# A change to a kernel

A Trainium2 kernel in raw Bass for eight cores. Each change is traced through the code before it is run; then its result is given, and at the end why.

## The inputs

From the reference program:

~~~python
D_MODEL = 1024
BATCH = 1
SEQ = 1024
DEPTH = 1
HEAD_DIM = D_MODEL // 16
ATTN_HEADS = 8
ATTN_KV_HEADS = 2
ATTN_GROUP = ATTN_HEADS // ATTN_KV_HEADS
ATTN_WIDTH = ATTN_HEADS * HEAD_DIM
KV_WIDTH = ATTN_KV_HEADS * HEAD_DIM
WINDOW = 128
BLOCK = 128
ROPE_THETA = 10000.0
POOL_WINDOWS = (2, 4, 8, 16)
POOL_GROUPS = 4
POOL_WIDTH = D_MODEL - ATTN_WIDTH
POOL_CH = POOL_WIDTH // POOL_GROUPS
MIX_WIDTH = ATTN_WIDTH + POOL_WIDTH
IN_WIDTH = ATTN_WIDTH + 2 * KV_WIDTH + POOL_WIDTH
PEER_HEADS = 8
PEER_N_KEYS = 128
PEER_N_EXPERTS = PEER_N_KEYS * PEER_N_KEYS
PEER_TOPK = 16
PEER_QDIM = 256
PEER_HALF = PEER_QDIM // 2
PEER_CHUNK = 128
DEEPNORM_ALPHA = (2.0 * DEPTH) ** 0.25
DEEPNORM_BETA = (8.0 * DEPTH) ** -0.25
LN_EPS = 1e-5
kernel_name = "hybrid_swa_sink_pool_peer_deepnorm_adaln"
_drawn_inputs = setup_inputs
def setup_inputs(seed: int = 0) -> dict:
    key = jax.random.key(seed)
    ks = jax.random.split(key, 20)
    def nrm(k, shape, s):
        return jax.random.normal(k, shape, jnp.float32) * s
    col_scale = jnp.concatenate([
        jnp.ones((ATTN_WIDTH + KV_WIDTH,), jnp.float32),
        jnp.full((KV_WIDTH + POOL_WIDTH,), DEEPNORM_BETA, jnp.float32)])
    return {
        "x": nrm(ks[0], (BATCH, SEQ, D_MODEL), 1.0),
        "c": nrm(ks[1], (BATCH, D_MODEL), 1.0),
        "w_ada": nrm(ks[2], (DEPTH, D_MODEL, 6 * D_MODEL), 0.1 * D_MODEL ** -0.5),
        "b_ada": nrm(ks[3], (DEPTH, 6 * D_MODEL), 0.02),
        "w_in": nrm(ks[4], (DEPTH, D_MODEL, IN_WIDTH), D_MODEL ** -0.5) * col_scale,
        "attn_sinks": nrm(ks[5], (DEPTH, ATTN_HEADS), 1.0),
        "w_pool": nrm(ks[6], (DEPTH, POOL_GROUPS, POOL_CH, POOL_CH), POOL_CH ** -0.5),
        "pool_scale": 1.0 + nrm(ks[7], (DEPTH, POOL_WIDTH), 0.02),
        "w_out": nrm(ks[8], (DEPTH, MIX_WIDTH, D_MODEL), DEEPNORM_BETA * MIX_WIDTH ** -0.5),
        "ln1_g": 1.0 + nrm(ks[9], (DEPTH, D_MODEL), 0.02),
        "ln1_b": nrm(ks[10], (DEPTH, D_MODEL), 0.02),
        "w_pq": nrm(ks[11], (DEPTH, D_MODEL, PEER_HEADS * PEER_QDIM), D_MODEL ** -0.5),
        "peer_k1": nrm(ks[12], (DEPTH, PEER_N_KEYS, PEER_HALF), PEER_HALF ** -0.5),
        "peer_k2": nrm(ks[13], (DEPTH, PEER_N_KEYS, PEER_HALF), PEER_HALF ** -0.5),
        "peer_u": nrm(ks[14], (DEPTH, PEER_N_EXPERTS, D_MODEL), D_MODEL ** -0.5),
        "peer_v": nrm(ks[15], (DEPTH, PEER_N_EXPERTS, D_MODEL), DEEPNORM_BETA),
        "ln2_g": 1.0 + nrm(ks[16], (DEPTH, D_MODEL), 0.02),
        "ln2_b": nrm(ks[17], (DEPTH, D_MODEL), 0.02),
    }
def setup_inputs(seed=0):
    import zlib
    import numpy as np
    out = dict(_drawn_inputs(seed))
    spreads = {}
    factors = {'attn_sinks': 8.0, 'pool_scale': 3.447, 'ln2_g': 2.86, 'ln2_b': 2.874}
    for name, (base, spread) in spreads.items():
        noise = np.random.default_rng([zlib.crc32(name.encode()), seed]).standard_normal(out[name].shape)
        drawn = base * np.exp(spread * noise) if base else spread * noise
        out[name] = __import__('jax').numpy.asarray(drawn.astype(out[name].dtype))
    for name, factor in factors.items():
        out[name] = (out[name] * factor).astype(out[name].dtype)
    return out
~~~

## The kernel

This version passes the check below. Parts that the changes do not touch are left out, as marked.

~~~python
from contextlib import ExitStack
import concourse.bass as bass
from concourse import mybir
ALU = mybir.AluOpType
ACT = mybir.ActivationFunctionType
AX = mybir.AxisListType
F32 = mybir.dt.float32
U32 = mybir.dt.uint32
CORES = 8
P = 128
D = 1024
DC = D // P
NB = 512
HD = 64
HALF = HD // 2
HEADS, KV_HEADS = 8, 2
QW, KVW = HEADS * HD, KV_HEADS * HD
ROTATED = HEADS + KV_HEADS
POOLS = (2, 4, 8, 16)
PG = len(POOLS)
PW = D - QW
QKV_W = QW + 2 * KVW
IN_W = QKV_W + PW
PEER_HEADS, KEYS, TOPK = 8, 128, 16
HALF_Q = 128
STEPS = PEER_HEADS * TOPK
FIRST = 2
ALPHA = 2.0 ** 0.25
EPS = 1e-5
NEG = -1e30
LOWEST = -3.0e38
RECTS = ((0, 2, 16), (2, 5, 5), (5, 8, 2), (8, 16, 1))
CAND = sum((a1 - a0) * w for a0, a1, w in RECTS)
SHIFT1, SCALE1, GATE1, SHIFT2, SCALE2, GATE2 = range(6)
KIND_ORDER = (SCALE1, SHIFT1, GATE1, SCALE2, SHIFT2, GATE2)
PIECE_J = 2
PIECES = DC // PIECE_J
ROWS = ("ln1_g", "ln1_b", "ln2_g", "ln2_b", GATE1, SCALE2, SHIFT2, GATE2)
ROW = {name: n for n, name in enumerate(ROWS)}
C_IDENT = 0
C_COUNT = C_IDENT + P
C_WIDTH = C_COUNT + CAND
M_MASK = 0
M_BAND = M_MASK + 2 * P
M_COS = M_BAND + PG * 2 * P
M_SIN = M_COS + 2 * HALF
M_WIDTH = M_SIN + 2 * HALF
PREV, OWN = 0, 1
OUT_PARTS = (slice(0, 5 * P), slice(5 * P, D))
SLOT = 2 * D
TILE = P // 2
PAIRED = 120
FOLD_AT = PAIRED + 4
HOT = 16
PER_SLOT = 2
HOT_SLOTS = HOT // PER_SLOT
RING = 15
NORM_AT = 105
UP, PICK, DOWN, MOD = "up", "pick", "down", "modulation"
UP_AFTER = (7, 7, 13, 19, 23, 29, 33, 39)
DOWN_AFTER = tuple(k | 1 for k in range(103, 103 + 2 * HOT_SLOTS, 2))
MOD_AFTER = (59, 65, 71, 77)
GATE_AT = MOD_AFTER[-1] + 3
EARLY_ROUTES, SECOND_ROUTE = 2, 3
ROUTE_AFTER = dict(zip(range(EARLY_ROUTES, PEER_HEADS), (8, 16, 24, 32, 40, 48)))
SOFT_AFTER = {21: (2, 3), 37: (4, 5), 52: (6, 7)}
SHARE_AFTER = {23: (2, 3), 39: (4, 5), 54: (6, 7)}
HALVES_AFTER, TURN_AT, SPREAD_FROM = 54, 55, 57
PAIRS_BY_QUERY = {7: 4}
PICKS_BY_QUERY = 2 * sum(PAIRS_BY_QUERY.values())
SOFT_BY_QUERY = {3: 0}
GELU_AT = UP_AFTER[-1] + 3
BATCH, GROUP = 4, 32
BATCHES, GROUPS, PER_GROUP = P // BATCH, P // GROUP, GROUP // BATCH
ROW_BUFS = 6
WEIGHT_LAG = 3
COLD = float(KEYS * KEYS)
def ring_order():
    order = [(UP, n) for n, k in enumerate(UP_AFTER) if k < 0]
    for k in range(STEPS):
        order.append((PICK, k))
        order += [(UP, n) for n, after in enumerate(UP_AFTER) if after == k]
        order += [(DOWN, n) for n, after in enumerate(DOWN_AFTER) if after == k]
        order += [(MOD, n) for n, after in enumerate(MOD_AFTER) if after == k]
    return order
ORDER = ring_order()
TURN = {event: n for n, event in enumerate(ORDER)}
def spread_after(b):
    return SPREAD_FROM + 1 * b // 1
def arrived(turn):
    return 16 * sum({PICK: 1, MOD: 0}.get(ORDER[n][0], PER_SLOT) for n in range(turn % RING, turn + 1, RING))
def on_vector(kind, n):
    return kind in (SCALE1, SHIFT1, GATE1, SCALE2) or (kind == SHIFT2 and n < PIECES - 1)
def pieces_used(kind, n):
    order = [(k, m) for k in KIND_ORDER for m in range(PIECES) if on_vector(k, m) == on_vector(kind, n)]
    return order.index((kind, n)) + 1
class Chain:
    def __init__(self, eng, sem):
        self.eng, self.sem, self.n = eng, sem, 0
    def step(self, ins):
        ins.then_inc(self.sem, 1)
        self.n += 1
    def wait(self):
        self.eng.wait_ge(self.sem, self.n)
    def link(self, ins):
        self.step(ins)
        self.wait()
def build(nc, d):
    with ExitStack() as ctx:
        sb = lambda n, s, t=F32: ctx.enter_context(nc.sbuf_tensor(n, s, t))
        sem = lambda n: ctx.enter_context(nc.semaphore(n))
        spare = sb("spare", [P, SLOT])
        early, win = sb("early", [P, 4 * SLOT]), sb("w_in_then_mix_then_wpq", [P, 5 * SLOT])
# ... lines 114 to 123 left out
        wpq = [s.rearrange("p (j n) -> p j n", j=DC) for s in (*ada_slot[0:3], *in_slot)]
        slots = [ada_slot[3], early[:, 3 * SLOT:4 * SLOT], *out_slot[0:2], spare[:, :], *ada_slot[0:3], *out_slot[2:4], *in_slot]
        hot_w = early[:, 0:HOT * P].rearrange("p (c t) -> p c t", c=HOT)
        uT = early[:, HOT * P:HOT * P + 2 * D].rearrange("p (b j e) -> p b j e", b=2, j=DC)
        one_col = early[:, HOT * P:HOT * P + 2 * GROUP * HOT].rearrange("p (b t c) -> p b t c", b=2, t=GROUP)
        ln2 = early[:, HOT * P:HOT * P + 2 * D].rearrange("p (a n) -> p a n", a=2)
        one_row = early[:, HOT * P + D:3 * SLOT].rearrange("p (b t e) -> p b t e", b=ROW_BUFS, t=BATCH)
        at = [0]
        def mix_buffer(width):
            at[0] += width
            return win[:, at[0] - width:at[0]]
        s_all = mix_buffer(HEADS * 2 * P).rearrange("p (h k) -> p h k", h=HEADS)
        rot_a, rot_b, qk = (mix_buffer((ROTATED + KV_HEADS) * HD) for _ in range(3))
# ... lines 137 to 139 left out
        at[0] = DC * QKV_W
# ... lines 141 to 144 left out
        const, mix_const = sb("const", [P, C_WIDTH]), sb("mix_const", [P, M_WIDTH])
        ident, count = const[:, C_IDENT:C_IDENT + P], const[:, C_COUNT:C_COUNT + CAND]
# ... lines 147 to 150 left out
        x, z, h2 = sb("x", [P, D]), sb("z", [P, D]), sb("h2", [P, D])
        h2T, keysT = sb("h2T", [P, DC, P]), sb("keysT", [P, 2, KEYS])
        sink, small, w_pool, pool_col = sb("sink", [P, HEADS]), sb("small", [P, 5, HEADS]), sb("w_pool", [P, PG, P]), sb("pool_col", [P, PG])
        stats, mv, rstd, power = sb("stats", [P, 2, 2, 6]), sb("mean_var", [P, 2, 2]), sb("rstd", [P, 2, 2]), sb("power", [P, 1])
        peer_qT, score = sb("peer_qT", [P, 2, 2, P]), sb("score", [P, PEER_HEADS, 2, KEYS])
# ... lines 156 to 162 left out
        hid, act_u, weight, diag = sb("hid", [P, STEPS]), sb("act_u", [P, STEPS]), sb("weight", [P, STEPS]), sb("diag", [P, 4, P])
        tile_diag = diag[:, :, :].rearrange("p b (c t) -> p (b c) t", c=2)
# ... lines 165 to 168 left out
        turn_keys, square, key_of_rank, before = (z[:, n * P:(n + 1) * P] for n in range(4))
        junk = z[:, 4 * P:5 * P]
        is_hot = mix_const[:, 0:TOPK * HOT].rearrange("p (k c) -> p k c", k=TOPK)
        shares = mix_const[:, 512:640]
        by_pick = mix_const[:, 640:1024].rearrange("p (a t) -> p a t", a=3)
        half_u, half_f = sb("half_u", [P, 2, P], U32), mix_const[:, 1024:1280].rearrange("p (a k) -> p a k", a=2)
        ident_tile, paired = sb("ident_tile", [P, TILE]), score[:, :, :, :].rearrange("p h a k -> p (h a k)")
        ps = ctx.enter_context(nc.psum_tensor("ps", [P, 8 * NB], F32))
        bank = lambda b, n=1: ps[:, b * NB:(b + n) * NB]
        c_in, head_in, b_in, xT_in, mix_in = sem("c_in"), sem("head_in"), sem("b_in"), sem("xT_in"), sem("mix_in")
        keys_in, w_out_in, out_stored = sem("keys_in"), sem("w_out_in"), sem("out_stored")
        w_qkv_in, w_pin_in = [sem(f"w_qkv_in{n}") for n in range(PIECES)], sem("w_pin_in")
        ada_in = [sem(f"ada_in{n}") for n in range(PIECES)]
        wpq_in = [sem(f"wpq_in{h}") for h in range(PEER_HEADS)]
# ... lines 183 to 194 left out
        y_done, mixb_ready, pv_done, mixa_ready = sem("y_done"), sem("mixb_ready"), sem("pv_done"), sem("mixa_ready")
        gate_done, gate_ready, scale2_done, shift2_done = sem("gate_done"), sem("gate_ready"), sem("scale2_done"), sem("shift2_done")
        out_done, var_ready, rstd_ready, h2_ready = sem("out_done"), sem("var_ready"), sem("rstd_ready"), sem("h2_ready")
        h2_turned, h2T_ready, x1_ready = sem("h2_turned"), sem("h2T_ready"), sem("x1_ready")
        q_done, qT_ready, key_scores_done, score_ready = sem("q_done"), sem("qT_ready"), sem("key_scores_done"), sem("score_ready")
        top_ready, soft_done, route_ready, gates_ready = sem("top_ready"), sem("soft_done"), sem("route_ready"), sem("gates_ready")
        hid_ready, gelu_done, weight_ready, diag_ready = sem("hid_ready"), sem("gelu_done"), sem("weight_ready"), sem("diag_ready")
        spare_clear = sem("spare_clear")
        by_pick_taken = sem("by_pick_taken")
        late_row_copied = sem("late_row_copied")
        gate2_in = [sem(f"gate2_in{n}") for n in range(PIECES)]
        slot_free, out_ready = sem("slot_free"), sem("out_ready")
        square_ready, norms_done, rank_ready, hot_keys_done, up_ready = sem("square_ready"), sem("norms_done"), sem("rank_ready"), sem("hot_keys_done"), sem("up_ready")
        u_turned, uT_ready, hot_hid_done, hot_gelu_done = sem("u_turned"), sem("uT_ready"), sem("hot_hid_done"), sem("hot_gelu_done")
        halves_ready, by_pick_turned, row_ones_ready = sem("halves_ready"), sem("by_pick_turned"), sem("row_ones_ready")
        spread_done, hot_w_ready, down_ready = sem("spread_done"), sem("hot_w_ready"), sem("down_ready")
        tile_ready, paired_copied = sem("tile_ready"), sem("paired_copied")
# ... lines 212 to 214 left out
        def _(sp):
            def load_kind(kind, first=0, end=PIECES):
                for n in range(first, end):
                    if kind != KIND_ORDER[0]:
                        before = KIND_ORDER[KIND_ORDER.index(kind) - 1]
                        sp.wait_ge(ada_by_dve if on_vector(before, n) else ada_by_pe, pieces_used(before, n))
                    sp.dma_start(wada[:, n, :, :], d["w_ada"][kind, n]).then_inc(ada_in[n], 16)
            sp.dma_start(c_col[:, :], d["c"]).then_inc(c_in, 16)
# ... lines 223 to 268 left out
            def root(n):
                pool.wait_ge(var_ready, n + 1)
                nc.gpsimd.tensor_tensor(rstd[:, n, 0:1], rstd[:, n, 1:2], power[:, :], ALU.pow).then_inc(rstd_ready, 1)
# ... lines 272 to 288 left out
            def gather_hot(turn, n, index):
                slot = slot_of(turn)
                for c in range(PER_SLOT):
                    pool.indirect_dma_start(slots[slot][:, c * D:(c + 1) * D], None, by_half,
                                            bass.IndirectOffsetOnAxis(ap=index[:, n * PER_SLOT + c:n * PER_SLOT + c + 1], axis=0),
                                            bounds_check=2 * KEYS * KEYS - 1, oob_is_err=False).then_inc(uv_in[slot], 16)
            def gather_pick(turn, k):
                if k % TOPK in (0, FIRST):
                    pool.wait_ge(route_ready, 2 * (k // TOPK) + (1 if k % TOPK == 0 else 2))
                slot = slot_of(turn)
                if k == STEPS - 1:
                    for part, landed in ((0, uv_in[slot]), (1, last_v_in)):
                        pool.indirect_dma_start(slots[slot][:, part * D:(part + 1) * D], None, by_half,
                                                bass.IndirectOffsetOnAxis(ap=last_u[:, part:part + 1], axis=0),
                                                bounds_check=2 * KEYS * KEYS - 1, oob_is_err=False).then_inc(landed, 16)
                else:
                    pool.indirect_dma_start(slots[slot], None, d["uv"], bass.IndirectOffsetOnAxis(ap=expert_u[:, k:k + 1], axis=0),
                                            bounds_check=KEYS * KEYS - 1, oob_is_err=False).then_inc(uv_in[slot], 16)
# ... lines 307 to 323 left out
        def _(act):
# ... lines 325 to 329 left out
            def norm_row(n):
                act.wait_ge(row_done, n + 1)
                copy(ln1[:, n, :], bank(4 + 2 * n, 2)).then_inc(row_copied, 1)
# ... lines 333 to 342 left out
            act.wait_ge(pool_in_done, 1)
            copy(pin[:, OWN, :], bank(2)).then_inc(pin_ready, 1)
            for r in range(2):
                act.wait_ge(negm_ready, r + 1)
# ... lines 347 to 349 left out
            for r in range(2):
# ... lines 351 to 355 left out
                if r == 0:
                    act.wait_ge(pool_in_done, 2)
                    copy(pin[:, PREV, :], bank(4)).then_inc(pin_ready, 1)
            for n in range(4):
                if n == 2:
                    act.wait_ge(pooled_done, 1)
                    copy(pooledT[:, :], bank(4)).then_inc(pooledT_ready, 1)
                act.wait_ge(pT_done, n + 1)
                copy(pT[:, 4 * n:4 * n + 4, :], bank(2 + n % 2).rearrange("p (j t) -> p j t", t=P)).then_inc(pT_ready, 1)
            act.wait_ge(pv_done, 1)
            copy(mixT[:, 0:4, :], bank(4).rearrange("p (j t) -> p j t", t=P)).then_inc(mixa_ready, 1)
            act.wait_ge(gate_done, 1)
            copy(gate[:, :], bank(6, 2)).then_inc(gate_ready, 1)
            for n in range(2):
                act.wait_ge(h2_turned, n + 1)
                copy(h2T[:, 4 * n:4 * n + 4, :], bank(4 + n).rearrange("p (j t) -> p j t", t=P)).then_inc(h2T_ready, 1)
            def copy_query(h):
                act.wait_ge(q_done, h + 1)
                if h >= 2:
                    act.wait_ge(key_scores_done, h - 1)
                copy(peer_qT[:, h % 2, :, :], bank(2 + h % 2)[:, 0:2 * P].rearrange("p (a t) -> p a t", a=2)).then_inc(qT_ready, 1)
            def copy_score(h):
                act.wait_ge(key_scores_done, h + 1)
                copy(score[:, h, :, :], bank(h % 2)[:, 0:2 * KEYS].rearrange("p (a k) -> p a k", a=2)).then_inc(score_ready, 1)
            def softmax(h):
                act.wait_ge(top_ready, h + 1)
                nc.scalar.activation(soft[:, h, :], soft[:, h, :], ACT.Exp, accum_out=soft_sum[:, h, 0:1]).then_inc(soft_done, 1)
            def weights(k):
                act.wait_ge(hid_ready, k + 1)
                nc.scalar.activation(act_u[:, k:k + 1], hid[:, k:k + 1], ACT.Gelu).then_inc(gelu_done, 1)
                act.wait_ge(gelu_done, k + 1)
                if k % TOPK == 0:
                    act.wait_ge(gates_ready, k // TOPK + 1)
                copy(weight[:, k:k + 1], act_u[:, k:k + 1], gates[:, k:k + 1]).then_inc(weight_ready, 1)
                act.wait_ge(weight_ready, k + 1)
                behind = 8 if k < PAIRED else 4
                if k >= behind:
                    act.wait_ge(slot_free, TURN[PICK, k - behind] + 1)
                if k < PAIRED:
                    copy(tile_diag[:, k % 8, :], ident_tile[:, :], weight[:, k:k + 1]).then_inc(diag_ready, 1)
                else:
                    copy(diag[:, k % 4, :], ident, weight[:, k:k + 1]).then_inc(diag_ready, 1)
            def turned_rows(c):
                act.wait_ge(u_turned, c + 1)
                if c >= 2:
                    act.wait_ge(hot_hid_done, c - 1)
                copy(uT[:, c % 2, :, :], bank(0, 2).rearrange("p (j e) -> p j e", j=DC)).then_inc(uT_ready, 1)
            def late_norm_row(n):
                act.wait_ge(row_done, 3 + n)
                copy(ln2[:, n, :], bank(0, 2)).then_inc(late_row_copied, 1)
            def hot_gelu(g):
                act.wait_ge(hot_hid_done, 4 * g + 4)
                nc.scalar.activation(hot_w[:, 4 * g:4 * g + 4, :], bank(2 + g % 2).rearrange("p (c t) -> p c t", c=4), ACT.Gelu).then_inc(hot_gelu_done, 1)
# ... lines 409 to 411 left out
            for h in range(1, PEER_HEADS):
# ... lines 413 to 417 left out
                for _ in range(2 * PAIRS_BY_QUERY.get(h, 0)):
                    if picks == 0:
                        act.wait_ge(tile_ready, 1)
                    weights(picks)
                    if picks == SECOND_ROUTE:
# ... lines 423 to 426 left out
            for what, n in ORDER:
                if what == UP:
                    for c in range(n * PER_SLOT, (n + 1) * PER_SLOT):
                        turned_rows(c)
                        if c % 4 == 0 and c > 0:
                            hot_gelu(c // 4 - 1)
                elif what == PICK:
                    if n >= PICKS_BY_QUERY:
                        weights(n)
                    if n == GELU_AT:
                        hot_gelu(HOT // 4 - 1)
                    for h in SOFT_AFTER.get(n, ()):
                        softmax(h)
                    if n == GATE_AT:
                        act.wait_ge(gate_done, 2)
                        copy(gate[:, :], bank(0, 2)).then_inc(gate_ready, 1)
                    for m in range(2):
                        if n == NORM_AT + 4 * m + 1:
                            late_norm_row(m)
                    if n == PAIRED + 1:
                        act.wait_ge(slot_free, TURN[PICK, PAIRED - 1] + 1)
                        for half in range(2):
                            copy(paired[:, half * D:(half + 1) * D], bank(4 + 2 * half, 2)).then_inc(paired_copied, 1)
        @block.tensor
        def _(pe):
            mm = nc.tensor.matmul
            def bias_row(b, half, row, start):
                return mm(bank(b + half), pick_row[:, row, :], rows[:, half * NB:(half + 1) * NB], start=start, stop=True)
            def add_piece(b, kind, n, start, stop):
                pe.wait_ge(ada_in[n], 16 * (KIND_ORDER.index(kind) + 1))
                for j in range(PIECE_J):
                    for half in range(2):
                        last = mm(bank(b + half), c_rep[:, n * PIECE_J + j, :], wada[:, n, j, half * NB:(half + 1) * NB],
                                  start=(start and j == 0), stop=(stop and j == PIECE_J - 1))
                last.then_inc(ada_by_pe, 1)
            def summed_rows(b, kind, acc, pieces=PIECES):
                pe.wait_ge(ada_by_dve, pieces_used(kind, pieces - 1))
                for half in range(2):
                    last = mm(bank(b + half), ones[:, :], acc[:, half * NB:(half + 1) * NB], start=(pieces == PIECES), stop=True)
                return last
            pe.wait_ge(set_up, 2)
            pe.wait_ge(rep_ready, 2)
            def norm_row(n):
                for half in range(2):
                    last = bias_row(4 + 2 * n if n < 2 else 0, half, n, True)
                last.then_inc(row_done, 1)
# ... lines 473 to 484 left out
            def project(j0, j1, w, *parts):
                for j in range(j0, j1):
                    for b, block_of, src, width in parts:
                        last = mm(bank(b)[:, 0:width], hT[:, j, block_of * P:(block_of + 1) * P], w[:, j, src:src + width],
                                  start=(j == 0), stop=(j == DC - 1))
                return last
# ... lines 491 to 513 left out
            def turn_probs(n):
                pe.wait_ge(probs_ready, n // 2 + 1)
                if n >= 2:
                    pe.wait_ge(pT_ready, n - 1)
                for i in range(4):
                    hd, b = 2 * n + i // 2, i % 2
                    last = nc.tensor.transpose(bank(2 + n % 2)[:, i * P:(i + 1) * P], s_all[:, hd, b * P:(b + 1) * P], ident)
                last.then_inc(pT_done, 1)
# ... lines 522 to 536 left out
            def project_out(js, start):
                for j in js:
                    for half in range(2):
                        last = mm(bank(half), mixT[:, j, :], w_out[:, j, half * NB:(half + 1) * NB], start=(start and j == js[0]), stop=(not start and j == js[-1]))
                return last
# ... lines 542 to 569 left out
            def queries(h):
                e = h % 2
                pe.wait_ge(wpq_in[h], 16)
                if h == 0:
                    pe.wait_ge(h2T_ready, 2)
                if h >= 2:
                    pe.wait_ge(qT_ready, h - 1)
                for a in range(2):
                    for j in range(DC):
                        last = mm(bank(2 + e)[:, a * P:(a + 1) * P], wpq[h][:, j, a * HALF_Q:(a + 1) * HALF_Q], h2T[:, j, :],
                                  start=(j == 0), stop=(j == DC - 1))
                last.then_inc(q_done, 1)
            def key_scores(h):
                e = h % 2
                pe.wait_ge(qT_ready, h + 1)
                if h >= 2:
                    pe.wait_ge(score_ready, h - 1)
                for a in range(2):
                    last = mm(bank(e)[:, a * KEYS:(a + 1) * KEYS], peer_qT[:, e, a, :], keysT[:, a, :], start=True, stop=True)
                last.then_inc(key_scores_done, 1)
            def add_half(k, half):
                slot = slots[TURN[PICK, k] % RING]
                return mm(bank(2 + half), diag[:, k % 4, :], slot[:, D + half * NB:D + (half + 1) * NB], start=False, stop=(k == STEPS - 1))
            def add_expert(k):
                pe.wait_ge(diag_ready, k + 1)
                add_half(k, 0)
                add_half(k, 1).then_inc(slot_free, 1)
            def add_pair(k):
                pe.wait_ge(diag_ready, k + 2)
                for half in range(2):
                    for c in range(2):
                        slot, cols = slots[TURN[PICK, k + c] % RING], slice(c * TILE, (c + 1) * TILE)
                        for r in range(2):
                            rows_r = slice(r * TILE, (r + 1) * TILE)
                            last = mm(bank(4 + 2 * r + half)[cols, :], tile_diag[rows_r, (k + c) % 8, :], slot[rows_r, D + half * NB:D + (half + 1) * NB],
                                      start=(k == 0), stop=(k == PAIRED - 2))
                        if half == 1:
                            last.then_inc(slot_free, 1)
            def fold_pairs():
                pe.wait_ge(paired_copied, 2)
                for half in range(2):
                    for r in range(2):
                        mm(bank(2 + half)[r * TILE:(r + 1) * TILE, :], ident_tile[:, :], paired[:, r * D + half * NB:r * D + (half + 1) * NB], start=False, stop=False)
            def turn_rows(c):
                turn = TURN[UP, c // PER_SLOT]
                pe.wait_ge(uv_in[turn % RING], arrived(turn))
                if c == 0:
                    pe.wait_ge(score_ready, PEER_HEADS)
                else:
                    pe.wait_ge(uT_ready, c)
                u = slots[turn % RING][:, (c % PER_SLOT) * D:(c % PER_SLOT + 1) * D]
                for j in range(DC):
                    last = nc.tensor.transpose(bank(0, 2)[:, j * P:(j + 1) * P], u[:, j * P:(j + 1) * P], ident)
                last.then_inc(u_turned, 1)
            def hot_hidden(c):
                pe.wait_ge(uT_ready, c + 1)
                if c >= 8 and c % 4 == 0:
                    pe.wait_ge(hot_gelu_done, c // 4 - 1)
                for j in range(DC):
                    last = mm(bank(2 + c // 4 % 2)[:, (c % 4) * P:(c % 4 + 1) * P], uT[:, c % 2, j, :], h2T[:, j, :], start=(j == 0), stop=(j == DC - 1))
                    if c % PER_SLOT == 0 and j == 0:
                        last.then_inc(slot_free, 1)
                last.then_inc(hot_hid_done, 1)
            def turn_by_pick():
                pe.wait_ge(uT_ready, HOT)
                pe.wait_ge(halves_ready, 1)
                for a, src in enumerate((half_f[:, 0, :], half_f[:, 1, :], shares)):
                    last = nc.tensor.transpose(bank(0)[:, a * P:(a + 1) * P], src, ident)
                last.then_inc(by_pick_turned, 1)
            def spread(b):
                g = b * BATCH // GROUP
                pe.wait_ge(row_ones_ready, b + 1)
                if b == 0:
                    pe.wait_ge(hot_gelu_done, HOT // 4)
                if b % PER_GROUP == 0 and g >= 2:
                    pe.wait_ge(hot_w_ready, g - 1)
                for t in range(b * BATCH, (b + 1) * BATCH):
                    last = mm(bank(2 + g % 2)[:, (t % GROUP) * HOT:(t % GROUP + 1) * HOT], one_row[:, b % ROW_BUFS, t % BATCH, :], one_col[:, g % 2, t % GROUP, :],
                              start=True, stop=True)
                last.then_inc(spread_done, 1)
            def add_hot(n):
                turn = TURN[DOWN, n]
                if n == 0:
                    pe.wait_ge(hot_w_ready, GROUPS)
                pe.wait_ge(uv_in[turn % RING], arrived(turn))
                for c in range(n * PER_SLOT, (n + 1) * PER_SLOT):
                    v_rows = slots[turn % RING][:, (c % PER_SLOT) * D:(c % PER_SLOT + 1) * D]
                    for half in range(2):
                        last = mm(bank(2 + half), hot_w[:, c, :], v_rows[:, half * NB:(half + 1) * NB], start=(c == 0), stop=False)
                last.then_inc(slot_free, 1)
            def add_modulation(n):
                turn = TURN[MOD, n]
                if n == 0:
                    pe.wait_ge(by_pick_taken, 1)
                pe.wait_ge(gate2_in[n], 16)
                for j in range(PIECE_J):
                    for half in range(2):
                        last = mm(bank(half), c_rep[:, n * PIECE_J + j, :], slots[turn % RING][:, j * D + half * NB:j * D + (half + 1) * NB],
                                  start=(n == 0 and j == 0), stop=False)
                last.then_inc(slot_free, 1)
                if n == PIECES - 1:
                    bias_row(0, 0, ROW[GATE2], False)
                    bias_row(0, 1, ROW[GATE2], False).then_inc(gate_done, 1)
# ... lines 673 to 685 left out
            for what, n in ORDER[:-2]:
# ... lines 687 to 692 left out
                        hot_hidden(HOT - 1)
                elif what == DOWN:
                    add_hot(n)
                elif what == MOD:
                    add_modulation(n)
                elif PICKS_BY_QUERY <= n < PAIRED and n % 2 == 1:
                    if n == TURN_AT:
                        turn_by_pick()
                    for b in range(BATCHES):
                        if spread_after(b) in (n - 2, n - 1):
                            spread(b)
                    add_pair(n - 1)
                    if n == NORM_AT:
                        pe.wait_ge(gate_ready, 2)
                        norm_row(2)
                    if n == NORM_AT + 4:
                        pe.wait_ge(late_row_copied, 1)
                        norm_row(3)
                elif n >= PAIRED:
                    add_expert(n)
                    if n == FOLD_AT:
                        fold_pairs()
            pe.wait_ge(diag_ready, STEPS - 1)
            add_half(STEPS - 2, 0)
            pe.wait_ge(diag_ready, STEPS)
            pe.wait_ge(last_v_in, 16)
            add_half(STEPS - 1, 0).then_inc(slot_free, 1)
            add_half(STEPS - 2, 1)
            add_half(STEPS - 1, 1).then_inc(slot_free, 1)
        @block.vector
        def _(dve):
            V = nc.vector
            chain = Chain(dve, dve_chain)
            dve.wait_ge(head_in, 32)
            V.tensor_tensor(ident_tile[:, :], ident[:, 0:TILE], ident[:, TILE:P], ALU.add).then_inc(tile_ready, 1)
            for lo in range(0, P, CAND):
                chain.step(V.tensor_scalar(iota_row[:, lo:min(lo + CAND, P)], count[:, 0:min(CAND, P - lo)], float(lo), None, ALU.add))
# ... lines 730 to 784 left out
            def scores_and_max(r):
                hs = slice(4 * r, 4 * r + 4)
                dve.wait_ge(scores_done, r + 1)
                V.scalar_tensor_tensor(s_all[:, hs, :], bank(2 * r, 2).rearrange("p (n k) -> p n k", n=4), HD ** -0.5,
                                       mix_const[:, M_MASK:M_MASK + 2 * P].unsqueeze(1).to_broadcast([P, 4, 2 * P]), ALU.mult, ALU.add).then_inc(s_ready, 1)
                dve.wait_ge(s_ready, r + 1)
                chain.link(V.tensor_reduce(small[:, 0, hs], s_all[:, hs, :], AX.X, ALU.max))
                chain.link(V.tensor_tensor(small[:, 0, hs], small[:, 0, hs], sink[:, hs], ALU.max))
                V.tensor_tensor(small[:, 3, hs], sink[:, hs], small[:, 0, hs], ALU.subtract)
                V.tensor_scalar(small[:, 1, hs], small[:, 0, hs], -1.0, None, ALU.mult).then_inc(negm_ready, 1)
            def denominators(r):
                hs = slice(4 * r, 4 * r + 4)
                dve.wait_ge(exp_done, r + 1)
                chain.link(V.tensor_tensor(small[:, 0, hs], small[:, 2, hs], small[:, 3, hs], ALU.add))
                V.reciprocal(small[:, 4, hs], small[:, 0, hs]).then_inc(rden_ready, 1)
# ... lines 800 to 826 left out
            def norm_root(n):
                chain.wait()
                chain.link(V.bn_aggr(mv[:, n, :], stats[:, n, :, :]))
                V.tensor_scalar_add(rstd[:, n, 1:2], mv[:, n, 1:2], EPS).then_inc(var_ready, 1)
            def centred(dst, n, gain):
                return V.scalar_tensor_tensor(dst, z[:, :], mv[:, n, 0:1], gain, ALU.subtract, ALU.mult)
# ... lines 833 to 875 left out
            def route_picks(h):
# ... lines 877 to 895 left out
                for k in range(TOPK):
                    last = V.scalar_tensor_tensor(picked[:, k, :], count, pos_f[:, k:k + 1], cand_e[:, :], ALU.is_equal, ALU.mult,
                                                  accum_out=expert_f[:, h, k:k + 1])
                    if k == FIRST - 1:
                        chain.link(last)
                        V.tensor_copy(expert_u[:, h * TOPK:h * TOPK + FIRST], expert_f[:, h, 0:FIRST]).then_inc(route_ready, 1)
                chain.link(last)
                if h == PEER_HEADS - 1:
                    for part in range(2):
                        V.tensor_scalar(last_u[:, part:part + 1], expert_f[:, h, TOPK - 1:TOPK], 2.0, float(part), ALU.mult, ALU.add)
                V.tensor_copy(expert_u[:, h * TOPK + FIRST:(h + 1) * TOPK], expert_f[:, h, FIRST:]).then_inc(route_ready, 1)
            def share(h):
                dve.wait_ge(soft_done, h + 1)
                ks = slice(h * TOPK, (h + 1) * TOPK)
                chain.link(V.reciprocal(soft_sum[:, h, 1:2], soft_sum[:, h, 0:1]))
                chain.link(V.tensor_scalar(shares[:, ks], soft[:, h, :], soft_sum[:, h, 1:2], None, ALU.mult))
                V.scalar_tensor_tensor(gates[:, ks], expert_f[:, h, :], COLD, shares[:, ks], ALU.is_lt, ALU.mult).then_inc(gates_ready, 1)
            def hidden(k):
                turn = TURN[PICK, k]
                dve.wait_ge(uv_in[turn % RING], arrived(turn))
                u = slots[turn % RING][:, 0:D]
                V.scalar_tensor_tensor(u, u, 1.0, h2[:, :], ALU.mult, ALU.mult, accum_out=hid[:, k:k + 1]).then_inc(hid_ready, 1)
            def halves():
                dve.wait_ge(route_ready, 2 * PEER_HEADS)
                V.tensor_scalar(half_u[:, 0, :], expert_u[:, :], 7, KEYS - 1, ALU.logical_shift_right, ALU.bitwise_and)
                chain.link(V.tensor_scalar(half_u[:, 1, :], expert_u[:, :], KEYS - 1, None, ALU.bitwise_and))
                V.tensor_copy(half_f[:, :, :], half_u[:, :, :]).then_inc(halves_ready, 1)
            def take_by_pick():
                dve.wait_ge(by_pick_turned, 1)
                dve.wait_ge(hot_hid_done, HOT)
                V.tensor_copy(by_pick[:, :, :], bank(0)[:, 0:3 * P].rearrange("p (a t) -> p a t", a=3)).then_inc(by_pick_taken, 1)
                dve.wait_ge(by_pick_taken, 1)
            def row_ones(b):
                if b >= ROW_BUFS:
                    dve.wait_ge(spread_done, b - ROW_BUFS + 1)
                shape, ts = [P, BATCH, P], slice(b * BATCH, (b + 1) * BATCH)
                V.tensor_tensor(one_row[:, b % ROW_BUFS, :, :], by_pick[:, 0, ts].unsqueeze(2).to_broadcast(shape), iota_row[:, :].unsqueeze(1).to_broadcast(shape),
                                ALU.is_equal).then_inc(row_ones_ready, 1)
            def col_ones(g):
                if g >= 2:
                    dve.wait_ge(spread_done, (g - 1) * PER_GROUP)
                shape, ts = [P, GROUP, HOT], slice(g * GROUP, (g + 1) * GROUP)
                chain.link(V.tensor_tensor(one_col[:, g % 2, :, :], by_pick[:, 1, ts].unsqueeze(2).to_broadcast(shape), hot_key[:, :].unsqueeze(1).to_broadcast(shape),
                                           ALU.is_equal))
                chain.step(V.tensor_tensor(one_col[:, g % 2, :, :], one_col[:, g % 2, :, :], by_pick[:, 2, ts].unsqueeze(2).to_broadcast(shape), ALU.mult))
            def hot_weight(g):
                if g == 0:
                    dve.wait_ge(hot_gelu_done, HOT // 4)
                dve.wait_ge(spread_done, (g + 1) * PER_GROUP)
                w = hot_w[:, :, g * GROUP:(g + 1) * GROUP].rearrange("p c t -> p t c")
                V.tensor_tensor(w, w, bank(2 + g % 2)[:, 0:GROUP * HOT].rearrange("p (t c) -> p t c", t=GROUP), ALU.mult).then_inc(hot_w_ready, 1)
            def rows_to_load():
                dve.wait_ge(hot_w_ready, GROUPS)
                chain.link(V.tensor_reduce(hot_used[:, :], hot_w[:, :, :], AX.X, ALU.max, apply_absolute_value=True))
                chain.link(V.tensor_scalar(hot_used[:, :], hot_used[:, :], 0.0, 2 * COLD, ALU.is_equal, ALU.mult))
                V.tensor_tensor(down_u[:, :], hot_used[:, :], hot_row[:, :], ALU.add).then_inc(down_ready, 1)
            def route(h):
                route_keys(h)
                route_picks(h)
# ... lines 955 to 1023 left out
def kernel(x, c, w_ada, b_ada, w_in, attn_sinks, w_pool, pool_scale, w_out, ln1_g, ln1_b,
# ... lines 1025 to 1028 left out
    def by_chunk(w):
        return np.ascontiguousarray(w.reshape(DC, P, -1).transpose(1, 0, 2))
    def by_piece(w, pieces):
        return np.ascontiguousarray(w.reshape(pieces, DC // pieces, P, -1).transpose(0, 2, 1, 3))
# ... lines 1033 to 1049 left out
    blocks = np.concatenate([np.zeros((P, D), x.dtype), x[0]], axis=0)
    maps = []
    for core in range(CORES):
# ... lines 1053 to 1055 left out
    d = {n: nc.dram_tensor(f"in_{n}_dram", a.shape, mybir.dt.from_np(a.dtype), kind="ExternalInput").ap() for n, a in maps[0].items()}
    d["out"] = nc.dram_tensor("out_dram", (P, D), F32, kind="ExternalOutput").ap()
# ... lines 1058 to 1061 left out
~~~

## The check

Each version is built for the chip and then run in the instruction-level simulator with its race detector on. The run must end, and the outputs must be finite and agree with the reference within bounds. A version can fail by a data race, a semaphore race, a deadlock, NaN or inf, wrong values, a read of memory that it has not written, or a refusal by the build. The simulator fills memory that was never written with NaN and refuses most reads of bytes that still belong to an earlier tile.

## Change 1, to the kernel above

~~~diff
--- before.py
+++ after.py
@@ -70,9 +70,13 @@
 PICKS_BY_QUERY = 2 * sum(PAIRS_BY_QUERY.values())
 SOFT_BY_QUERY = {3: 0}
 GELU_AT = UP_AFTER[-1] + 3
+ORDER_OF = (0, 16, 64, 8)
+HEADS_EACH = PEER_HEADS // len(ORDER_OF)
+H2_AT = (25, 47, 91)
+H2_PICKS = HEADS_EACH * TOPK
 BATCH, GROUP = 4, 32
 BATCHES, GROUPS, PER_GROUP = P // BATCH, P // GROUP, GROUP // BATCH
-ROW_BUFS = 6
+ROW_BUFS = 4
 WEIGHT_LAG = 3
 COLD = float(KEYS * KEYS)
 def ring_order():
@@ -94,6 +98,9 @@
 def pieces_used(kind, n):
     order = [(k, m) for k in KIND_ORDER for m in range(PIECES) if on_vector(k, m) == on_vector(kind, n)]
     return order.index((kind, n)) + 1
+def swapped(tensor, mask):
+    blocks = tensor.rearrange("p (x f y) -> p x f y", f=2, y=mask)
+    return blocks[:, :, 0, :], blocks[:, :, 1, :]
 class Chain:
     def __init__(self, eng, sem):
         self.eng, self.sem, self.n = eng, sem, 0
@@ -127,7 +134,8 @@
         uT = early[:, HOT * P:HOT * P + 2 * D].rearrange("p (b j e) -> p b j e", b=2, j=DC)
         one_col = early[:, HOT * P:HOT * P + 2 * GROUP * HOT].rearrange("p (b t c) -> p b t c", b=2, t=GROUP)
         ln2 = early[:, HOT * P:HOT * P + 2 * D].rearrange("p (a n) -> p a n", a=2)
-        one_row = early[:, HOT * P + D:3 * SLOT].rearrange("p (b t e) -> p b t e", b=ROW_BUFS, t=BATCH)
+        one_row = early[:, HOT * P + 2 * GROUP * HOT:HOT * P + 2 * GROUP * HOT + ROW_BUFS * BATCH * P].rearrange("p (b t e) -> p b t e", b=ROW_BUFS, t=BATCH)
+        h2_other = early[:, 3 * SLOT - D:3 * SLOT]
         at = [0]
         def mix_buffer(width):
             at[0] += width
@@ -173,6 +181,11 @@
         by_pick = mix_const[:, 640:1024].rearrange("p (a t) -> p a t", a=3)
         half_u, half_f = sb("half_u", [P, 2, P], U32), mix_const[:, 1024:1280].rearrange("p (a k) -> p a k", a=2)
         ident_tile, paired = sb("ident_tile", [P, TILE]), score[:, :, :, :].rearrange("p h a k -> p (h a k)")
+        last_order = w_pool[:, 1, :]
+        tile_by = mix_const[:, M_COS:M_COS + 2 * TILE].rearrange("p (n t) -> p n t", n=2)
+        h2_turns = (w_pool[:, 0, :], w_pool[:, 2, :], w_pool[:, 3, :])
+        ident_tiles = (ident_tile[:, :], tile_by[:, 0, :], ident_tile[:, :], tile_by[:, 1, :])
+        h2_of = (h2[:, :], h2_other, h2[:, :], h2_other)
         ps = ctx.enter_context(nc.psum_tensor("ps", [P, 8 * NB], F32))
         bank = lambda b, n=1: ps[:, b * NB:(b + n) * NB]
         c_in, head_in, b_in, xT_in, mix_in = sem("c_in"), sem("head_in"), sem("b_in"), sem("xT_in"), sem("mix_in")
@@ -202,6 +215,7 @@
         spare_clear = sem("spare_clear")
         by_pick_taken = sem("by_pick_taken")
         late_row_copied = sem("late_row_copied")
+        order_ready, h2_turn_done, h2_moved = sem("order_ready"), sem("h2_turn_done"), sem("h2_moved")
         gate2_in = [sem(f"gate2_in{n}") for n in range(PIECES)]
         slot_free, out_ready = sem("slot_free"), sem("out_ready")
         square_ready, norms_done, rank_ready, hot_keys_done, up_ready = sem("square_ready"), sem("norms_done"), sem("rank_ready"), sem("hot_keys_done"), sem("up_ready")
@@ -366,6 +380,20 @@
             copy(mixT[:, 0:4, :], bank(4).rearrange("p (j t) -> p j t", t=P)).then_inc(mixa_ready, 1)
             act.wait_ge(gate_done, 1)
             copy(gate[:, :], bank(6, 2)).then_inc(gate_ready, 1)
+            act.wait_ge(y_done, 1)
+            act.wait_ge(tile_ready, 1)
+            def set_order(dst, src, mask):
+                (to_0, to_1), (from_0, from_1) = swapped(dst, mask), swapped(src, mask)
+                copy(to_0, from_1)
+                copy(to_1, from_0).then_inc(order_ready, 1)
+            set_order(w_pool[:, 0, :], ident, ORDER_OF[1])
+            set_order(w_pool[:, 1, :], ident, ORDER_OF[3])
+            set_order(tile_by[:, 0, :], ident_tile[:, :], ORDER_OF[1])
+            set_order(tile_by[:, 1, :], ident_tile[:, :], ORDER_OF[3])
+            act.wait_ge(order_ready, 2)
+            set_order(w_pool[:, 2, :], w_pool[:, 0, :], ORDER_OF[2])
+            set_order(w_pool[:, 3, :], w_pool[:, 1, :], ORDER_OF[2])
+            act.wait_ge(order_ready, 6)
             for n in range(2):
                 act.wait_ge(h2_turned, n + 1)
                 copy(h2T[:, 4 * n:4 * n + 4, :], bank(4 + n).rearrange("p (j t) -> p j t", t=P)).then_inc(h2T_ready, 1)
@@ -373,7 +401,13 @@
                 act.wait_ge(q_done, h + 1)
                 if h >= 2:
                     act.wait_ge(key_scores_done, h - 1)
-                copy(peer_qT[:, h % 2, :, :], bank(2 + h % 2)[:, 0:2 * P].rearrange("p (a t) -> p a t", a=2)).then_inc(qT_ready, 1)
+                dst, src, mask = peer_qT[:, h % 2, :, :].rearrange("p a t -> p (a t)"), bank(2 + h % 2)[:, 0:2 * P], ORDER_OF[h // HEADS_EACH]
+                if mask:
+                    (to_0, to_1), (from_0, from_1) = swapped(dst, mask), swapped(src, mask)
+                    copy(to_0, from_1)
+                    copy(to_1, from_0).then_inc(qT_ready, 1)
+                else:
+                    copy(dst, src).then_inc(qT_ready, 1)
             def copy_score(h):
                 act.wait_ge(key_scores_done, h + 1)
                 copy(score[:, h, :, :], bank(h % 2)[:, 0:2 * KEYS].rearrange("p (a k) -> p a k", a=2)).then_inc(score_ready, 1)
@@ -392,9 +426,14 @@
                 if k >= behind:
                     act.wait_ge(slot_free, TURN[PICK, k - behind] + 1)
                 if k < PAIRED:
-                    copy(tile_diag[:, k % 8, :], ident_tile[:, :], weight[:, k:k + 1]).then_inc(diag_ready, 1)
+                    copy(tile_diag[:, k % 8, :], ident_tiles[k // H2_PICKS], weight[:, k:k + 1]).then_inc(diag_ready, 1)
                 else:
-                    copy(diag[:, k % 4, :], ident, weight[:, k:k + 1]).then_inc(diag_ready, 1)
+                    copy(diag[:, k % 4, :], last_order, weight[:, k:k + 1]).then_inc(diag_ready, 1)
+            def move_h2(n):
+                act.wait_ge(h2_turn_done, n + 1)
+                if n >= 1:
+                    act.wait_ge(hid_ready, n * H2_PICKS)
+                copy(h2_of[n + 1], bank(0, 2)).then_inc(h2_moved, 1)
             def turned_rows(c):
                 act.wait_ge(u_turned, c + 1)
                 if c >= 2:
@@ -433,6 +472,8 @@
                 elif what == PICK:
                     if n >= PICKS_BY_QUERY:
                         weights(n)
+                    if n - 2 in H2_AT:
+                        move_h2(H2_AT.index(n - 2))
                     if n == GELU_AT:
                         hot_gelu(HOT // 4 - 1)
                     for h in SOFT_AFTER.get(n, ()):
@@ -596,12 +637,15 @@
                 add_half(k, 1).then_inc(slot_free, 1)
             def add_pair(k):
                 pe.wait_ge(diag_ready, k + 2)
+                if k and ORDER_OF[k // H2_PICKS] // TILE != ORDER_OF[(k - 1) // H2_PICKS] // TILE:
+                    pe.wait_ge(slot_free, TURN[PICK, k - 1] + 1)
                 for half in range(2):
                     for c in range(2):
                         slot, cols = slots[TURN[PICK, k + c] % RING], slice(c * TILE, (c + 1) * TILE)
                         for r in range(2):
                             rows_r = slice(r * TILE, (r + 1) * TILE)
-                            last = mm(bank(4 + 2 * r + half)[cols, :], tile_diag[rows_r, (k + c) % 8, :], slot[rows_r, D + half * NB:D + (half + 1) * NB],
+                            home = r ^ (ORDER_OF[k // H2_PICKS] // TILE)
+                            last = mm(bank(4 + 2 * home + half)[cols, :], tile_diag[rows_r, (k + c) % 8, :], slot[rows_r, D + half * NB:D + (half + 1) * NB],
                                       start=(k == 0), stop=(k == PAIRED - 2))
                         if half == 1:
                             last.then_inc(slot_free, 1)
@@ -610,7 +654,20 @@
                 for half in range(2):
                     for r in range(2):
                         mm(bank(2 + half)[r * TILE:(r + 1) * TILE, :], ident_tile[:, :], paired[:, r * D + half * NB:r * D + (half + 1) * NB], start=False, stop=False)
+            def turn_h2(m, k):
+                pe.wait_ge(order_ready, 6)
+                pe.wait_ge(uT_ready, PER_SLOT * sum(after < k for after in UP_AFTER))
+                if m == len(H2_AT) - 1:
+                    pe.wait_ge(gate_ready, 2)
+                if m >= 1:
+                    pe.wait_ge(h2_moved, m)
+                for half in range(2):
+                    cols = slice(half * NB, (half + 1) * NB)
+                    last = mm(bank(half), h2_turns[m], h2_of[m][:, cols], start=True, stop=True)
+                last.then_inc(h2_turn_done, 1)
             def turn_rows(c):
+                if UP_AFTER[c // PER_SLOT] >= H2_AT[0]:
+                    pe.wait_ge(h2_moved, 1)
                 turn = TURN[UP, c // PER_SLOT]
                 pe.wait_ge(uv_in[turn % RING], arrived(turn))
                 if c == 0:
@@ -632,6 +689,7 @@
                 last.then_inc(hot_hid_done, 1)
             def turn_by_pick():
                 pe.wait_ge(uT_ready, HOT)
+                pe.wait_ge(h2_moved, len(H2_AT) - 1)
                 pe.wait_ge(halves_ready, 1)
                 for a, src in enumerate((half_f[:, 0, :], half_f[:, 1, :], shares)):
                     last = nc.tensor.transpose(bank(0)[:, a * P:(a + 1) * P], src, ident)
@@ -696,6 +754,8 @@
                 elif what == MOD:
                     add_modulation(n)
                 elif PICKS_BY_QUERY <= n < PAIRED and n % 2 == 1:
+                    if n in H2_AT:
+                        turn_h2(H2_AT.index(n), n)
                     if n == TURN_AT:
                         turn_by_pick()
                     for b in range(BATCHES):
@@ -703,7 +763,7 @@
                             spread(b)
                     add_pair(n - 1)
                     if n == NORM_AT:
-                        pe.wait_ge(gate_ready, 2)
+                        pe.wait_ge(h2_moved, len(H2_AT))
                         norm_row(2)
                     if n == NORM_AT + 4:
                         pe.wait_ge(late_row_copied, 1)
@@ -914,7 +974,9 @@
                 turn = TURN[PICK, k]
                 dve.wait_ge(uv_in[turn % RING], arrived(turn))
                 u = slots[turn % RING][:, 0:D]
-                V.scalar_tensor_tensor(u, u, 1.0, h2[:, :], ALU.mult, ALU.mult, accum_out=hid[:, k:k + 1]).then_inc(hid_ready, 1)
+                if k % H2_PICKS == 0 and k:
+                    dve.wait_ge(h2_moved, k // H2_PICKS)
+                V.scalar_tensor_tensor(u, u, 1.0, h2_of[k // H2_PICKS], ALU.mult, ALU.mult, accum_out=hid[:, k:k + 1]).then_inc(hid_ready, 1)
             def halves():
                 dve.wait_ge(route_ready, 2 * PEER_HEADS)
                 V.tensor_scalar(half_u[:, 0, :], expert_u[:, :], 7, KEYS - 1, ALU.logical_shift_right, ALU.bitwise_and)
@@ -923,7 +985,16 @@
             def take_by_pick():
                 dve.wait_ge(by_pick_turned, 1)
                 dve.wait_ge(hot_hid_done, HOT)
-                V.tensor_copy(by_pick[:, :, :], bank(0)[:, 0:3 * P].rearrange("p (a t) -> p a t", a=3)).then_inc(by_pick_taken, 1)
+                flat = mix_const[:, 640:1024]
+                for g, mask in enumerate(ORDER_OF):
+                    rows_g = slice(g * H2_PICKS, (g + 1) * H2_PICKS)
+                    if mask:
+                        (to_0, to_1), (from_0, from_1) = swapped(flat[rows_g, :], mask), swapped(bank(0)[rows_g, 0:3 * P], mask)
+                        V.tensor_copy(to_0, from_1)
+                        last = V.tensor_copy(to_1, from_0)
+                    else:
+                        V.tensor_copy(flat[rows_g, :], bank(0)[rows_g, 0:3 * P])
+                last.then_inc(by_pick_taken, 1)
                 dve.wait_ge(by_pick_taken, 1)
             def row_ones(b):
                 if b >= ROW_BUFS:
~~~

### Trace

1. Hunks in order.
- Constants: `ORDER_OF`, `HEADS_EACH` = 2, `H2_AT`, `H2_PICKS` = 32. `ROW_BUFS` goes from 6 to 4.
- `swapped`: a view exchanging adjacent column blocks of width `mask`.
- `early`: `one_row` shrinks; `h2_other` is new.
- Aliases: `w_pool[:, 0..3, :]` hold permutations; `tile_by` lies in `mix_const`.
- Semaphores: `order_ready`, `h2_turn_done`, `h2_moved`.
- ScalarE: six `set_order` calls, a permuting `copy_query`, new diagonal sources, `move_h2` at picks 27, 49 and 93.
- TensorE: `add_pair` chooses `home`; `turn_h2` writes banks 0 and 1; extra waits in `turn_rows`, `turn_by_pick` and at `NORM_AT`.
- VectorE: `hidden` reads `h2_of`; `take_by_pick` undoes the orders.

2. Space. `hot_w` is `early` 0..2048, `one_col` 2048..3072. `one_row` starts at 2048+1024 = 3072 as before and takes 4·4·128 = 2048, ending at 5120. `h2_other` is 5120..6144. `uT` and `ln2` end at 4096. No live views overlap. What `early` held in the attention phase is in left-out lines; none of the printed pick-phase views covers 5120..6144 any more. No tensor is added.

3. `mix_const`: `M_COS` = 256+1024 = 1280, so `tile_by` is 1280..1408, which is exactly `M_WIDTH`. `half_f` ends at 1280. Could rotation still be reading cos and sin? ScalarE first executes `act.wait_ge(y_done, 1)`, and TensorE raises `y_done` after the scores made from rotated q and k. The same wait covers the pooling matmuls that read `w_pool`. `ident` is covered by `tile_ready`, which VectorE raises after `head_in`. No printed step has TensorE wanting `gate_ready` before `y_done`.

4. Permutations. `w_pool[:,0]` has row p at column p^16, and `[:,1]` at p^8. The order of increments is w0, w1, t0, t1, w2, w3; `order_ready` ≥ 2 precedes the reads of w0 and w1. The first copy of each pair carries no increment, but the Trainium skill's PSUM page gives ScalarE a strict FIFO queue, and the second copy's increment comes at its completion. w2 is p^80 and w3 is p^72. Starting from order 0: turn 0 gives 16, turn 1 gives 16^80 = 64, turn 2 gives 64^72 = 8. This equals `ORDER_OF`.

5. Do routes agree with those rows? `copy_query` swaps both 128-column halves of `peer_qT`; mask 64 uses blocks of 128, so no swap crosses a half. `peer_qT` is the stationary operand in `key_scores`, so score partitions are permuted for head h by group h//2. Picks 32g..32g+31 belong to exactly those heads. Indices, gates and gathered rows all follow the same order, and `hidden(k)` uses `h2_of[k // 32]`.

6. Does the sum return to token order? For masks 16 and 8, `tile_by` has row p at (p%64)^mask. For mask 64 the tile identity stays and `home = r ^ 1`. Picks 120..127 are in group 3 and use `last_order`, p^8. Original-order `h2T` feeds the hot experts, and `fold_pairs` adds original-order halves. All contributions match.

7. Row tiles sharing a bank: at k = 64, row tile 0 moves from banks 4/5 to 6/7, which row tile 1 wrote up to k = 63. The skill's PSUM page says two row tiles in one bank and quadrant collide. `pe.wait_ge(slot_free, TURN[PICK, k - 1] + 1)` runs at k = 64 and k = 96 (0→1→0). All increments of earlier turns are issued by TensorE before it: UPs end after 39, the MOD after 59 precedes 64, DOWNs begin after 103. The last c = 1, r = 1 matmul of pick 63 raises the count, and matmuls finish in order. So the bank handover is ordered.

8. Banks 0 and 1.
- n = 25: five UPs have `after` < 25, so `uT_ready` ≥ 10; ScalarE has read rows 0..9. Row 10 (UP after 29) waits `h2_moved` ≥ 1.
- n = 47: `uT_ready` ≥ 16 and `h2_moved` ≥ 1. `turn_by_pick` at 55 waits `h2_moved` ≥ 2.
- n = 91: `gate_ready` ≥ 2 covers the modulation read at pick 80. `norm_row(2)` at 105 waits `h2_moved` ≥ 3, which implies the dropped `gate_ready` wait.
No open read meets a write.

9. h2 buffers. `move_h2(1)` overwrites `h2`: `hid_ready` ≥ 32 ends hidden 0..31, and turn 0's read finished before `h2_turn_done` 1. `move_h2(2)` overwrites `h2_other`: `hid_ready` ≥ 64, and turn 1 is done. Turn m waits `h2_moved` ≥ m, and hidden 32, 64, 96 wait 1, 2, 3. The use of `h2` in the left-out final lines cannot be seen; printed, `centred` reads `z`.

10. Could these waits form a cycle? hidden(32) needs ScalarE at pick 27, which needs hid 28 and TensorE at n = 25, whose earlier pairs need hid 24. hidden(64) needs pick 49, then n = 47. hidden(96) needs pick 93, then n = 91, with spreads finished at n = 89 (`spread_after(31)` = 88). All needs lie behind VectorE's position. At 55, TensorE wants `h2_moved` 2, given after weights(49), needing hid 50. `softmax` at 52 comes later than 49 on ScalarE.

11. `ROW_BUFS` 4: `row_ones(b)` waits `spread_done` ≥ b-3, that is spread(b-4), with `spread_after` 53+b, so run at n = 54+b or 55+b. Before it TensorE needs the pair ending at n-2 ≤ 53+b, thus hid 54+b. If VectorE places `row_ones(b)` at its `spread_after`, 57+b, those are done. That placement line is left out; the constant's name and TensorE's use of it agree with it.

12. `take_by_pick`: rows 0, 32, 64 and 96 are the pick groups, and columns 384 divide by 128, 32 and 16. Inputs are one PSUM view, outputs fp32 SBUF, legal for VectorE. Each instruction has a single tensor input, so the two-input quadrant hang does not arise. The last increment follows the other copies in VectorE's FIFO, and `by_pick_taken` is still raised once.

13. `copy_query` splits into two ScalarE copies, and only the second raises `qT_ready`. TensorE's waits therefore cover both, and counts are unchanged. Diagonal reads come after `order_ready` ≥ 6 on ScalarE; `turn_h2` waits the same.

14. Weighing. Algebra, banks, buffers and waits close on printed lines. The riskiest new access is the overwrite of `h2` and `h2_other`, closed by `act.wait_ge(hid_ready, n * H2_PICKS)` together with `h2_turn_done`. Remaining doubt lies in left-out uses of `early`, `h2` and VectorE's ordering. The forecast is that the version will pass.

Verdict before the run: it passes the check (chance of passing: 82 in 100).

### Result

The version passed the check. It also gave the right result on a Trainium2 chip.

## Why change 1 passed

A near version failed with a data race:

~~~text
PsumBankConflict: PSUM bank conflict (core 0): PE WRITE(ps) and the earlier PE WRITE(ps) both use PSUM bank 6, partitions 0-31, and nothing orders them: the earlier instruction is PE instruction #847 and engine PE is only synchronized with PE instructions through #829. PSUM collision: two Tensor Engine matmuls from different row tiles (stationary operands at SBUF partitions 64 and 0, tiling mode 64x64) write the same PSUM bank quadrant (partitions 0-63 and 0-63) without ordering. The PE array runs different row tiles of one tiling mode concurrently; on trn2 this is NRT error 1004 (PSUM_COLLISION) at 4 or more fp32 columns per matmul and silently wrong sums at 1-2 columns.
[cut]
~~~

From that version to this one:

~~~diff
--- before.py
+++ after.py
@@ -638,4 +638,6 @@
             def add_pair(k):
                 pe.wait_ge(diag_ready, k + 2)
+                if k and ORDER_OF[k // H2_PICKS] // TILE != ORDER_OF[(k - 1) // H2_PICKS] // TILE:
+                    pe.wait_ge(slot_free, TURN[PICK, k - 1] + 1)
                 for half in range(2):
                     for c in range(2):
~~~

The risk lies in `add_pair`. `home = r ^ (ORDER_OF[k // H2_PICKS] // TILE)` flips at k = 64 and back at k = 96, because `ORDER_OF` // 64 is 0, 0, 1, 0. At k = 64 row tile 0 starts writing bank 6, which row tile 1 wrote for picks 0 to 63.

The Trainium skill's PSUM page states the rule, and the message repeats it: two matmuls from different row tiles must not be in one bank and quadrant together, and software has to order them. Queue order alone is not enough.

The near version differs only by lacking `pe.wait_ge(slot_free, TURN[PICK, k - 1] + 1)`. Its message names bank 6, stationary partitions 64 and 0, and output partitions 0-63 twice. That fits the c = 0, half = 0 write at k = 64. The message prints no k, but its numbers agree. `spread(7)`, issued just before that pair, rests through `row_ones(7)` on `spread(3)`. From there, pair 60 (8 matmuls), `spread(4)` and `spread(5)` (8) and the first two matmuls of pair 62 make 18, the distance from #829 to #847, and the second of those two is row tile 1's write to bank 6. PE had been synchronized only through #829, short of #847.

With the wait, TensorE stalls until pick 63's last matmul (half 1, c = 1, r = 1) has completed. TensorE raises `slot_free` in turn order, so no later turn can fill the count early. The skill's TensorE page has matmuls completing in program order, so the earlier row-tile writes are finished too. k = 96 gets the same wait. The other new risks close in the trace, partly on left-out lines.

The trace in hindsight. The forecast was right. Step 7 decided it: it found the row-tile swap at k = 64 and k = 96 and the `slot_free` wait that orders it, and the near version's failure confirms that this wait is what matters. Steps 2, 3, 9, 10 and 11 rested in part on left-out lines: earlier uses of `early`, the pooling matmuls' reads of `w_pool`, the last uses of `h2`, and VectorE's order of work, including where it places `row_ones`. The simulator pass shows no fault there for the checker, and the chip run gave the right result.

To carry over. When a change redirects a TensorE row tile to a PSUM bank that another row tile has been writing, check at every switch for a wait on the completion of the earlier tile's last matmul, since queue order does not separate them.
